# A change to a kernel

A Trainium2 kernel in raw Bass. Each change is traced through the code before it is run; then its result is given, and at the end why.

## The inputs

From the reference program:

~~~python
D_MODEL = 1024
BATCH = 1
SEQ = 256
DEPTH = 2
CHUNK = 64
Q_BLOCK = 128
N_MIXERS = 3
EPS = 1e-6
RET_HEADS = 4
RET_DK = D_MODEL
RET_DV = 2 * D_MODEL
RET_HK = RET_DK // RET_HEADS
RET_HV = RET_DV // RET_HEADS
RET_IN = 2 * RET_DK + 2 * RET_DV
ROPE_BASE = 10000.0
FOX_HEADS = 16
FOX_HD = 64
FOX_W = FOX_HEADS * FOX_HD
FOX_IN = 4 * FOX_W + FOX_HEADS
FOX_FORGET_BIAS = 2.0
GLA_HEADS = 4
GLA_DK = D_MODEL // 2
GLA_DV = D_MODEL
GLA_HK = GLA_DK // GLA_HEADS
GLA_HV = GLA_DV // GLA_HEADS
GLA_RANK = 16
GLA_TAU = 16.0
GLA_IN = 2 * GLA_DK + 2 * GLA_DV + GLA_RANK
MAX_POS_OFFSET = 100000
DEPTH_2 = 1
ATTN_WIDTH = D_MODEL // 2
ATTN_HEADS = 8
ATTN_HEAD_DIM = ATTN_WIDTH // ATTN_HEADS
DILATED_PAIRS = ((128, 1), (512, 4), (2048, 16))
ATTN_BLOCK = 128
ROPE_THETA = 10000.0
HGRN_WIDTH = D_MODEL - ATTN_WIDTH
HGRN_EXPAND = 128
HGRN_HEADS = HGRN_WIDTH // HGRN_EXPAND
HGRN_CHUNK = 16
MIX_WIDTH = ATTN_WIDTH + HGRN_WIDTH
NORM_EPS = 1e-6
_drawn_inputs = setup_inputs
def setup_inputs(seed=0):
    out = dict(first_inputs(seed))
    for name, value in second_inputs(seed + 1).items():
        if name != "x":
            out[name + "_2"] = value
    return out
def setup_inputs(seed=0):
    import zlib
    import numpy as np
    out = dict(_drawn_inputs(seed))
    spreads = {}
    factors = {'norm_g': 4.666,
     'fox_b_f': 3.889,
     'fox_q_gain': 8.0,
     'fox_k_gain': 8.0,
     'final_g': 4.754,
     'norm1_w_2': 4.29,
     'hgrn_norm_w_2': 6.869,
     'norm2_w_2': 4.286,
     'final_norm_w_2': 2.716}
    for name, (base, spread) in spreads.items():
        noise = np.random.default_rng([zlib.crc32(name.encode()), seed]).standard_normal(out[name].shape)
        drawn = base * np.exp(spread * noise) if base else spread * noise
        out[name] = __import__('jax').numpy.asarray(drawn.astype(out[name].dtype))
    for name, factor in factors.items():
        out[name] = (out[name] * factor).astype(out[name].dtype)
    return out
~~~

## The kernel

This version passes the check below. Parts that the changes do not touch are left out, as marked.

~~~python
from contextlib import ExitStack
import concourse.bass as bass
import numpy as np
from concourse import mybir
P = 128
D = 1024
S = 256
EPS = 1e-6
FF = 2816
NEG = -1.0e30
F32 = mybir.dt.float32
F32R = mybir.dt.float32r
# ... lines 13 to 66 left out
    def wait_ge(self, sem, n):
        if n > self.passed.get(id(sem), 0):
            self.passed[id(sem)] = n
            self.eng.wait_ge(sem, n)
NR, NH, UW = 8, 3, 1024
FIRST_FOX, AHEAD = 64, (42, 44, 46, 48)
def rows_of(W, c0, w, k0, nk):
    return W[k0 * P:(k0 + nk) * P, c0:c0 + w].rearrange("(k p) n -> p k n", p=P)
def weight_stream(mod_w, W0, ret_w_out, W1, fox_w_out, W2, w_out2, WG, w_down):
    def chunk(W, c0):
        return [("w", [(rows_of(W, c0, 512, k, 2), 0)], 512) for k in range(0, 8, 2)]
    def outer(W, nk, columns=(0, 1)):
        ks = list(range(0, nk, 2))
        front = [("w", [(rows_of(W, 512 * c, 512, k, 2), 0)], 512) for k in ks[:-2] for c in columns]
        return front + [("w", [(rows_of(W, c, 512, k, 2), 0)], 512) for c in (0, 512) for k in ks[-2:]]
    def mod(layer, k, c0):
        return ("mod", [(rows_of(mod_w[layer], c0, D, k, 1), 0)], D, layer, k, c0)
    out = []
    for k in range(0, 8, 2):
        out += [("w", [(rows_of(W0, 2048, 1024, k + i, 1), 0)], 1024) for i in range(2)]
        out.append(("w", [(rows_of(W0, 4096, 512, k, 2), 0)], 512))
    main = [u for c in range(4) for u in chunk(W0, 512 * c)]
    for c0 in (4096 + 512, 2048 + 1024, 4096 + 1024, 2048 + 1536, 4096 + 1536):
        main += chunk(W0, c0)
    main += outer(ret_w_out, 16, (1, 0))
    mods = [mod(1, k, c0) for k in range(8) for c0 in (0, D)] + [mod(0, k, 2 * D) for k in range(8)]
    after = (-1, 0, 1, 2, 3, 9, 11, 13, 16, 18, 20, 23, 25, 27, 30, 32, 34, 35, 36, 38, 39, 40, 41, 42)
    fox = [u for c in range(8) for u in chunk(W1, 512 * c)]
    for n in range(-1, len(main)):
        if n >= 0:
            out.append(main[n])
        out += [fox[j] + (FIRST_FOX + j,) for j in range(4) if AHEAD[j] == n]
        out += [mods[j] for j in range(24) if after[j] == n]
    for n, u in enumerate(fox):
        if n >= 4:
            out.append(u)
        if n == 3:
            out.append(("f", [(rows_of(W1, 4096, 16, 0, 8), 0)], 16))
        if 4 <= n < 20 and n % 2 == 0:
            out.append(mod(1, (n - 4) // 2, 2 * D))
    out += outer(fox_w_out, 8)
    for c in (4, 3, 0, 1, 2, 5, 6):
        out += chunk(W2, 512 * c)
    out += outer(w_out2, 8, (1, 0))
    for c in range(5):
        out += chunk(WG, 512 * c) + chunk(WG, FF + 512 * c)
    for k in range(0, 8, 2):
        out.append(("w", [(rows_of(WG, 2560, 256, k, 2), 0), (rows_of(WG, FF + 2560, 256, k, 2), 256)], 512))
    return out + outer(w_down, 22, (1, 0))
def attention_groups(h0s):
    out = []
    for h in h0s:
        out += [(0, (h, h + 2, h + 4, h + 6)), (0, (h + 1, h + 3, h + 5, h + 7))]
        out += [(1, (h + z, h + z + 2)) for z in (0, 1, 4, 5)]
    return out
def attention_steps(n, paired):
    return [[("flip", i - 1)] * (1 <= i <= n) + [("logits", i + z) for z in range(2)] * (i < n and i % 2 == 0)
# ... lines 124 to 130 stand in the diff
    with ExitStack() as ctx:
        def sb(name, shape, dt=F32):
            return ctx.enter_context(nc.sbuf_tensor(name, shape, dt))
        sig = Signals(lambda name: ctx.enter_context(nc.semaphore(name)))
        raw = sb("raw", [P, NR, UW])
        whi = sb("whi", [P, NH, UW], F32R)
        wlo = sb("wlo", [P, NH, UW], F32R)
        ahi = sb("ahi", [P, 30, S], F32R)
        alo = sb("alo", [P, 30, S], F32R)
        x = sb("x", [P, 2, D])
        acc = sb("acc", [P, 3 * D])
        gate = sb("gate", [P, 2, D])
        head = sb("head", [P, C_DEC])
        idf = head[:, C_ID:C_ID + 128]
        tri = head[:, C_TRI:C_TRI + 128]
        invf = head[:, C_INV:C_INV + 1]
        ones_r = sb("ones", [P, P], F32R)
        ones = ones_r[:, :].bitcast(F32)
        idb = sb("idb", [P, P], BF16)
        zmd = sb("zmd", [P, 2, P])
        rows = zmd[:, 0, :]
        cols = sb("cols", [P, 44])
        mbc = sb("mbc", [P, 16])
        mb1 = sb("mb1", [P, 8])
        cact = sb("cact", [P, 8])
        AB = sb("AB", [P, 2, 16])
        st = sb("st", [P, 80])
        with nc.sbuf_tensor("arena", [P, 13888], F32) as arena:
            pass
        arena_r = sb("arena_r", [P, 13888], F32R)
        rowc = sb("rowc", [8, P])
        n1f = sb("n1f", [P, 8])
        lbs = sb("lbs", [P, 2, 4])
        gains = sb("gains", [P, 2])
        selb = sb("selb", [P, 16], BF16)
        cparts = sb("cparts", [P, 2, 112], BF16)
        cumT = sb("cumT", [P, S], BF16)
        bf = sb("bf", [P, 16])
        fz = sb("fz", [P, 4, 32])
        spare = sb("spare", [P, 1])
        G = [ctx.enter_context(nc.psum_tensor(f"G{i}", [P, 512], F32)) for i in range(4)]
        T = [ctx.enter_context(nc.psum_tensor(f"T{i}", [P, 512], F32)) for i in range(4)]
        Z = G + T
        def region(at, n):
            assert at + n <= 13888
            return arena[:, at:at + n]
        def col(t, k):
            return t[:, k:k + 1]
        g_col = cols[:, 0:16].rearrange("p (a k) -> p a k", a=2)
        n1_col, n2_col, hn_col, lb_col = cols[:, 16:24], cols[:, 24:32], cols[:, 32:36], cols[:, 36:44]
        xn0 = region(0, 2048).rearrange("p (m d) -> p m d", m=2)
        macc = region(2048, 1024).rearrange("p (r a n) -> p r a n", r=2, a=2)
        tmp_r = region(3072, 256)
        tmp_k = region(3328, 256)
        posi = region(13312, 256).bitcast(I32)
# ... lines 186 to 188 left out
        group_of = {k: g for g, ks in enumerate(SUMMED) for k in ks}
        def columns_made(g):
            return sum(2 * len(ks) + 1 for ks in SUMMED[:g]) + len(SUMMED[g]) + 1
        def x0_made(k):
            g = group_of[k]
            return columns_made(g) + SUMMED[g].index(k) + 1
        def xT_made(k):
            return 4 + k // 2 + 1
        def mod_tile(g):
            n = P * len(SUMMED[g])
# ... lines 199 to 291 left out
        def _(e):
# ... lines 293 to 307 left out
            def products(u, m, accs, a0, first, last):
                on_.wait_ge(sig["used"], item_of[u] + 1)
                if first and accs[2] is not None:
                    on_.wait_ge(*accs[2][m])
                hi, lo = tiles_of(u)
                for k in range(2):
                    kt = a0 + k
                    on_.wait_ge(*ready[kt, m])
                    ah, al = ahi[:, kt, m * P:(m + 1) * P], alo[:, kt, m * P:(m + 1) * P]
                    wh, wl = hi[:, k * 512:(k + 1) * 512], lo[:, k * 512:(k + 1) * 512]
                    o = Z[accs[m]][:, :]
                    e.matmul(o, ah, wh, start=first and k == 0, stop=False)
                    e.matmul(o, ah, wl, start=False, stop=False)
                    done = e.matmul(o, al, wh, start=False, stop=last and k == 1)
                done.then_inc(sig["g"], 1)
                products_n[0] += 1
                done_at[u, m] = products_n[0]
# ... lines 325 to 345 left out
            def unit(u, accs, a0, first, last):
                for m in range(2):
                    products(u, m, accs, a0, first, last)
# ... lines 349 to 354 left out
            def keep_warm(n):
                on_.wait_ge(sig["ones"], 1)
                for _ in range(n):
                    e.matmul(T[3][:, :], warm[:, 0:P], warm, start=True, stop=True)
            keep_warm(9)
# ... lines 360 to 363 left out
            keep_warm(16)
# ... lines 365 to 374 left out
                    ready[slot + k0 + k, m] = (sig["x_split"], 4 * p + (2 + 2 * (k // 2) if n < 4 else 1 + k))
            def turn_x0(b):
                on_.wait_ge(sig["xn"], 2 if b < 2 else 4)
                transposes(G[b], [xn0[:, m, k * P:(k + 1) * P] for k in (2 * b, 2 * b + 1) for m in range(2)], "x0_turned")
            def own_rows(g, i, a):
                r0 = VECTOR_ROWS[g]
                o = sums_at(SUMMED[g][i], a)
                for r in range(r0, 8):
                    for c in range(0, P, 32):
                        e.matmul(o[c:c + 32, :], mod_tile(g)[:, a, r, i * P + c:i * P + c + 32], cact[:, r:r + 1].to_broadcast([P, 32]),
                                 start=i == 0 and a == 0 and r == r0, stop=False)
            def other_rows(g, i, a):
                on_.wait_ge(sig["macc"], g + 1)
                for c in range(0, P, 32):
                    d = e.matmul(sums_at(SUMMED[g][i], a)[c:c + 32, :], macc[:, g % 2, a, i * P + c:i * P + c + 32], ones[:, 0:32],
                                 start=False, stop=a == 1 and i == len(SUMMED[g]) - 1)
                return d
            def shift_scale(g):
                on_.wait_ge(sig["cact"], 1)
                on_.wait_ge(sig["ones"], 2)
                for i, n in mod_in[g]:
                    on_.wait_ge(sig[f"mod_in{i}"], n)
                for i in range(len(SUMMED[g])):
                    for a in range(2):
                        own_rows(g, i, a)
                for i in range(len(SUMMED[g])):
                    for a in range(2):
                        d = other_rows(g, i, a)
                d.then_inc(sig["sums"], 1)
                for k in SUMMED[g]:
                    for m in range(2):
                        ready[k, m] = (sig["x0"], k + 1)
            def rows_unit(u, k, columns=(0, 1)):
                on_.wait_ge(sig["used"], item_of[u] + 1)
                on_.wait_ge(*ready[k, 0])
                hi, lo = tiles_of(u)
                for c in columns:
                    wh, wl = hi[:, c * 512:(c + 1) * 512], lo[:, c * 512:(c + 1) * 512]
                    for m in range(2):
                        ah, al = ahi[:, k, m * P:(m + 1) * P], alo[:, k, m * P:(m + 1) * P]
                        o = G[2 * c + m][:, :]
                        e.matmul(o, ah, wh, start=k == 0, stop=False)
                        e.matmul(o, ah, wl, start=False, stop=False)
                        done = e.matmul(o, al, wh, start=False, stop=k == 7)
                    done.then_inc(sig["g"], 1)
                    products_n[0] += 1
                    done_at[u, c] = products_n[0]
            on_.wait_ge(sig["filled"], 1)
            on_.wait_ge(sig["rows_in"], 16 * 9)
            t = bank("rows", sig["rows_read"], 3)
            e.transpose(t[:, 0:P], rows[:, :], idf).then_inc(sig["rows_turned"], 1)
# ... lines 426 to 441 stand in the diff
                    rows_unit(u, k, (1,))
                else:
                    rows_unit(u, k)
# ... lines 445 to 453 stand in the diff
            ring[:] = [(sig["sg"], 1), (sig["sg"], 2), (sig["mod0"], columns_made(1)), (sig["mod0"], columns_made(4))]
            at[0] = 2
            def scores(h):
                on_.wait_ge(sig["rope"], 4 * h + 20)
                t = bank(("scores", h), sig["ST"], h + 1)
                for a in range(2):
                    e.matmul(t[:, 0:256], kT[:, 2 * h + a, 0:128], qT[:, 2 * h + a, :], start=a == 0, stop=a == 1)
                for a in range(2):
                    d = e.matmul(t[:, 256:384], kT[:, 2 * h + a, 128:256], qT[:, 2 * h + a, 128:256], start=a == 0, stop=a == 1)
                d.then_inc(sig["scores"], 1)
            u = 12
            for c in range(4):
                b = c % 2
                accs = pair(b)
                for k in range(4):
                    for z in range(2):
                        products_turned(u, z, accs, 2 * k, k == 0, k == 3)
                    u += 1
                    if c == 3 and k >= 2:
                        scores(k - 2)
                for z in range(2):
                    freed(b, z, "rope", 4 * (2 * c + z) + 2)
            def weigh(h):
                on_.wait_ge(sig["vh"], 2 * h + 2)
                on_.wait_ge(sig["ST"], h + 1)
                t = bank(("weigh", h, 0), sig["normed"], 2 * h + 1)
                e.matmul(t[:, :], ST[:, h, 0:128], vh[:, h % 2, 0, :], start=True, stop=True).then_inc(sig["weigh"], 1)
                t = bank(("weigh", h, 1), sig["normed"], 2 * h + 2)
                e.matmul(t[:, :], ST[:, h, 128:256], vh[:, h % 2, 0, :], start=True, stop=False)
                e.matmul(t[:, :], ST[:, h, 256:384], vh[:, h % 2, 1, :], start=False, stop=True).then_inc(sig["weigh"], 1)
            lefts = [0]
            def left(tiles, slot, sem, n, at_bank=None):
                on_.wait_ge(sig[sem], n)
                i = lefts[0] = lefts[0] + 1
                t = bank(("left", i), sig["left_lo"], i, at_bank)
                transposes(t, tiles, "left_turned")
                for k in range(2):
                    for m in range(2):
                        ready[slot + k, m] = (sig["left_lo"], i)
            def left_on(h, k):
                left([on[:, h % 2, m, (k + i) * P:(k + i + 1) * P] for i in range(2) for m in range(2)],
                     8 + 4 * h + k, "gated", 2 * h + 2)
            def after_ss(part):
                if part == 0:
                    on_.wait_ge(sig["used"], SS1 + 1)
                    bank("ss1", sig["mod1"], 2)
                t = T[bank_of["ss1"]]
                for j in range(4 * part, 4 * part + 4):
                    for c in range(0, P, 32):
                        d = e.matmul(t[c:c + 32, j:j + 1], acc[:, j * P + c:j * P + c + 32], ones[:, 0:1], start=True, stop=True)
                if part == 3:
# ... lines 505 to 537 left out
            for m in range(2):
                products(u + 1, m, (0, 1, None), 22, False, True)
                for i in range(2):
                    products(u + 2 + i, m, (2, 3, None), 20 + 2 * i, False, i == 1)
# ... lines 542 to 580 left out
            for m in range(2):
                for k in range(4):
                    products(u + k, m, accs, 2 * k, k == 0, k == 3)
# ... lines 584 to 767 left out
            for k in range(4):
                for m in range(2):
                    products(u, m, accs, 16 + 2 * k, k == 0, k == 3)
# ... lines 771 to 911 left out
            for m in range(2):
                products(u + 1, m, (0, 1, None), 20, False, True)
                products(u + 2, m, (2, 3, None), 18, False, False)
                if m == 0:
                    products(u + 3, m, (2, 3, None), 20, False, True)
# ... lines 917 to 935 left out
        def _(e):
# ... lines 937 to 974 left out
            def ring_to(u):
                while done[0] <= item_of[u]:
                    item()
            def root(o, ss, n, name, at_, act_name, act_n):
                ts(o, ss, 1.0 / n, EPS, ALU.mult, ALU.add, name)
                on_.wait_ge(sig[act_name], act_n)
                e.reciprocal(o, o).then_inc(sig[name], 1)
            e.memset(warm, 1.0).then_inc(sig["ones"], 1)
            on_.wait_ge(sig["id_in"], 16)
            ts(ones_r[:, :], idf, 0.0, 1.0, ALU.mult, ALU.add, "ones")
            mod_n = [0]
            def mod_sums(g, r0, r1):
                raw0, o = mod_tile(g), macc[:, g % 2, :, 0:P * len(SUMMED[g])]
                on_.wait_ge(sig["cact"], 1)
                on_.wait_ge(sig["sums"], max(g - 1, 0))
                for r in range(r0, r1):
                    i, n = mod_in[g][r // 4 if len(SUMMED[g]) > 1 else 0]
                    on_.wait_ge(sig[f"mod_in{i}"], n)
                    on_.wait_ge(sig["mod_sum"], mod_n[0] if r else 0)
                    a = raw0[:, :, r, :]
                    last = r == VECTOR_ROWS[g] - 1
                    mod_n[0] += not last
                    if r == 0:
                        ts(o, a, col(cact, 0), None, ALU.mult, None, "mod_sum")
                    else:
                        stt(o, a, col(cact, r), o, ALU.mult, ALU.add, "macc" if last else "mod_sum")
            def modulated(g):
                k, n = SUMMED[g][0], len(SUMMED[g])
                both = T[2 + k // 4][:, 64 * (k % 4):64 * (k % 4) + 64 * n].rearrange("p (k a n) -> p k a n", a=2, n=32)
                on_.wait_ge(sig["sums"], g + 1)
                on_.wait_ge(sig["columns"], 3)
                for i in range(n):
                    ts(AB[:, 0, k + i:k + i + 1], both[:, i, 1, 0:1], mb1[:, k + i:k + i + 1], g_col[:, 0, k + i:k + i + 1], ALU.add, ALU.mult, "mod0")
                tt(AB[:, 0, 8 + k:8 + k + n], both[:, :, 0, 0], mbc[:, k:k + n], ALU.add, "mod0")
            def x0_full(k):
                on_.wait_ge(sig["mod0"], columns_made(group_of[k]))
                on_.wait_ge(sig["xn"], xT_made(k))
                on_.wait_ge(sig["x0"], k - 3)
                ts(stage0[:, k % 4, :], xT[:, k, :], col(AB[:, 0, :], k), col(AB[:, 0, :], 8 + k), ALU.mult, ALU.add, "mod0")
            def x0_low(k):
                on_.wait_ge(sig["h_hi"], k + 1)
                on_.wait_ge(sig["mod0"], x0_made(k))
                tt(alo[:, k, :], stage0[:, k % 4, :], ahi[:, k, :].bitcast(F32), ALU.subtract, "x0")
            on_.wait_ge(sig["sq"], 2)
            ts(st[:, 0:2], st[:, 0:2], 1.0 / D, EPS, ALU.mult, ALU.add, "rms")
            on_.wait_ge(sig["rms_act"], 1)
            e.reciprocal(st[:, 0:2], st[:, 0:2]).then_inc(sig["rms"], 1)
            mod_sums(0, 0, 4)
            on_.wait_ge(sig["rows_turned"], 1)
            t = T[bank_of["rows"]]
            copy(cols[:, 0:44], t[:, 8:52], "columns")
            copy(mbc[:, :], t[:, 54:70], "columns")
            ts(mb1[:, :], t[:, 62:70], 1.0, None, ALU.add, None, "columns")
            mod_sums(0, 4, VECTOR_ROWS[0])
            copy(gains[:, 1:2], t[:, 53:54], "rows_read")
            ts(gains[:, 0:1], t[:, 52:53], 0.125, None, ALU.mult, None, "rows_read")
            on_.wait_ge(sig["columns"], 1)
            tt(n1f[:, :], t[:, 70:78], n1_col, ALU.mult, "rows_read")
            for g, us in enumerate(((0, 1, 2), (3, 4, 5), (6, 7, 8), (9,), (10, 11))):
# ... lines 1034 to 1044 stand in the diff
            ring_to(11)
            tt(lbs[:, 0, :], lb_col[:, 0:4], lb_col[:, 4:8], ALU.subtract, "rows_read")
            def x_split(n, slot, k0, m, stage, pairs=(0, 1)):
                p = SPLIT_ORDER.index(n)
                ms = slice(m * P, m * P + P)
                for z in pairs:
                    b = slot + k0 + 2 * z
                    on_.wait_ge(sig["x_act"], 2 * p + z + 1)
                    copy(ahi[:, b:b + 2, ms], stage[:, (2 * p + z) % 4, :, :], "x_split")
                    on_.wait_ge(sig["x_split"], 4 * p + 1 + 2 * z)
                    tt(alo[:, b:b + 2, ms], stage[:, (2 * p + z) % 4, :, :], ahi[:, b:b + 2, ms].bitcast(F32), ALU.subtract, "x_split")
            def x_low(n, slot, k0, m, scale):
                p = SPLIT_ORDER.index(n)
                t, ms = T[bank_of["x", n]], slice(m * P, m * P + P)
                on_.wait_ge(sig["x_act"], 2 * p + 2)
                for k in range(4):
                    b = slot + k0 + k
                    stt(alo[:, b, ms], t[:, k * P:(k + 1) * P], scale(k0 + k), ahi[:, b, ms].bitcast(F32), ALU.mult, ALU.subtract, "x_split")
            stage1 = acc[:, 2048:3072].rearrange("p (z n s) -> p z n s", z=4, n=2)
            def rope(n, src):
                on_.wait_ge(sig["sincos"], 2)
                on_.wait_ge(sig["rope"], 4 * n)
                A, B = (rot[:, i, :].rearrange("p (t n) -> p t n", t=2) for i in range(2))
                s = src[:, :].rearrange("p (t n) -> p t n", t=2)
                tt(A, s, bc(cs[:, 0, None, :], P, 2, S), ALU.mult, "rope")
                tt(B, s, bc(cs[:, 1, None, :], P, 2, S), ALU.mult, "rope")
                o = (qT, kT)[n // 4]
                b = 2 * (n % 4)
                on_.wait_ge(sig["rope"], 4 * n + 2)
                tt(o[:, b, :], A[:, 0, :], B[:, 1, :], ALU.subtract, "rope")
                tt(o[:, b + 1, :], B[:, 0, :], A[:, 1, :], ALU.add, "rope")
            def angles(part):
                BIG, PI = 12582912.0, 3.1415925
                if part == 0:
                    on_.wait_ge(sig["small_in"], 48)
                    copy(posf, posi, "posf")
                    on_.wait_ge(sig["small_in"], 48)
                    on_.wait_ge(sig["posf"], 1)
                    ts(tmp_r, posf, invf, None, ALU.mult, None, "angle")
                    on_.wait_ge(sig["angle"], 1)
                    ts(tmp_k, tmp_r, 1.0 / (2 * np.pi), BIG, ALU.mult, ALU.add, "angle")
                    on_.wait_ge(sig["angle"], 2)
                    ts(tmp_k, tmp_k, BIG, None, ALU.subtract, None, "angle")
                elif part == 1:
                    for i, step in enumerate((6.28125, 1014 * 2.0 ** -19, 2 * np.pi - 6.28125 - 1014 * 2.0 ** -19)):
                        on_.wait_ge(sig["angle"], 3 + i)
                        stt(tmp_r, tmp_k, -step, tmp_r, ALU.mult, ALU.add, "angle")
                else:
                    on_.wait_ge(sig["angle"], 6)
                    ts(tmp_k, tmp_r, np.pi / 2, -2 * np.pi, ALU.is_gt, ALU.mult, "angle")
                    on_.wait_ge(sig["angle"], 7)
                    stt(tmp_k, tmp_r, np.pi / 2, tmp_k, ALU.add, ALU.add, "angle")
# ... lines 1097 to 1247 left out
            for c in range(4):
# ... lines 1249 to 1263 left out
                if c == 0:
                    ring_to(u + 2)
                    on_.wait_ge(sig["forget_pe"], 2)
                    on_.wait_ge(sig["small_in"], 48)
# ... lines 1268 to 1647 left out
        def _(e):
# ... lines 1649 to 1659 left out
            def ring_to(u):
                while done[0] <= item_of[u]:
                    n = done[0]
                    done[0] += 1
                    if items[n][0] == "mod":
                        continue
                    on_.wait_ge(sig[f"raw{n % NR}"], landed[n])
                    if items[n][0] == "f":
                        act(narrow[:, :, 0, :], raw_tile(n).rearrange("p (k n) -> p k n", n=16), ACT.Copy, "narrow_hi")
                        continue
                    v = unit_of[n]
                    if v in own_tiles:
                        on_.wait_ge(sig["scores"], 4)
                        on_.wait_ge(sig["weigh"], 8)
                        on_.wait_ge(sig["ST"], 4)
                    elif before_it(v) is not None:
                        on_.wait_ge(sig["g"], done_at[before_it(v), 1])
                    act(tiles_of(v)[0], raw_tile(n), ACT.Copy, "hi")
            def x_act(n, stage, k0, f, scale, shift=None, halves=(0, 1)):
                p = SPLIT_ORDER.index(n)
                t = T[bank_of["x", n]]
                on_.wait_ge(sig["x_turned"], n + 1)
                for z in halves:
                    on_.wait_ge(sig["x_split"], 4 * (p - 2) + 3 + z)
                    for i in range(2):
                        k = 2 * z + i
                        act(stage[:, (2 * p + z) % 4, i, :], t[:, k * P:(k + 1) * P], f, "x_act" if i else None,
                            scale=scale(k0 + k), bias=shift(k0 + k) if shift else 0.0)
            def x_high(n, slot, k0, m, scale):
                p = SPLIT_ORDER.index(n)
                t, ms = T[bank_of["x", n]], slice(m * P, m * P + P)
                on_.wait_ge(sig["x_turned"], n + 1)
                for k in range(4):
                    act(ahi[:, slot + k0 + k, ms], t[:, k * P:(k + 1) * P], ACT.Copy, "x_act" if k % 2 else None, scale=scale(k0 + k))
            def sqrt_table():
                on_.wait_ge(sig["ones"], 2)
                act(spare[:, 0:1], ones[:, 0:1], ACT.Sqrt)
            lefts = [0]
            def left_high(slot):
                i = lefts[0] = lefts[0] + 1
                on_.wait_ge(sig["left_turned"], i)
                act(ahi[:, slot:slot + 2, :], T[bank_of["left", i]][:, :].rearrange("p (k n) -> p k n", k=2), ACT.Copy, "left_hi")
            e.dma_start(head[:, 0:128], consts[:, 0:128]).then_inc(sig["id_in"], 16)
            e.dma_start(rowc[:, :], c_in.rearrange("a (r n) -> (a r) n", n=P)).then_inc(sig["c_in"], 16)
            on_.wait_ge(sig["c_turned"], 1)
            act(cact[:, :], T[bank_of["c"]][:, 0:8], ACT.Silu, "cact")
            for m in range(2):
                on_.wait_ge(sig[f"x_in{m}"], 16)
                act(xn0[:, m, :], x[:, m, :], ACT.Square, "sq", accum=st[:, m:m + 1])
            on_.wait_ge(sig["rms"], 1)
            act(st[:, 0:2], st[:, 0:2], ACT.Sqrt, "rms_act")
            def normal(k0):
                on_.wait_ge(sig["rms"], 2)
                for m in range(2):
                    act(xn0[:, m, k0 * P:(k0 + 4) * P], x[:, m, k0 * P:(k0 + 4) * P], ACT.Copy, "xn", scale=col(st, m))
            def x0_copy(b):
                on_.wait_ge(sig["x0_turned"], b + 1)
                act(xT[:, 2 * b:2 * b + 2, :], G[b][:, :].rearrange("p (k n) -> p k n", k=2), ACT.Copy, "xn")
            def x0_high(k):
                on_.wait_ge(sig["mod0"], columns_made(group_of[k]))
                on_.wait_ge(sig["xn"], xT_made(k))
# ... lines 1721 to 1732 stand in the diff
                return lambda k: col(AB[:, layer, :], k)
            def mod_shift(layer):
                return lambda k: col(AB[:, layer, :], 8 + k)
            stage1 = acc[:, 2048:3072].rearrange("p (z n s) -> p z n s", z=4, n=2)
            def values_of(h, c, b):
                on_.wait_ge(sig["g"], c)
                on_.wait_ge(sig["weigh"], 2 * h - 2)
                for m in range(2):
                    act(vh[:, h % 2, m, :], G[2 * b + m][:, :], ACT.Copy, "vh")
            def gates_of(h, banks):
                for m in range(2):
                    on_.wait_ge(sig["gated"], 2 * h + m - 1)
                    act(sgr[:, m, :], banks[m][:, :], ACT.Silu, "sg")
            values_of(0, done_at[10, 0], 0)
            ring_to(13)
            values_of(1, done_at[10, 1], 1)
            on_.wait_ge(sig["g"], done_at[11, 1])
            gates_of(0, T[0:2])
            ring_to(14)
            on_.wait_ge(sig["x0"], 8)
            e.dma_start(dec, consts[:, C_DEC:C_DEC + 1536].rearrange("p (h n) -> p h n", h=4)).then_inc(sig["dec_in"], 16)
            u = 12
            for c in range(4):
                for k in range(4):
                    ring_to(u + 2)
                    u += 1
                    if c == 0 and k == 2:
                        on_.wait_ge(sig["rows_read"], 4)
                        act(lbs[:, 1, :], lbs[:, 0, :], ACT.Sigmoid, "lb", scale=-1.0)
                        on_.wait_ge(sig["lb"], 1)
                        act(lbs[:, 0, :], lbs[:, 0, :], ACT.Sigmoid, "lb")
                    elif c == 0 and k == 3:
                        on_.wait_ge(sig["angle"], 10)
                        act(cs[:, 0, :], tmp_k, ACT.Sin, "sincos")
                        act(cs[:, 1, :], tmp_r, ACT.Sin, "sincos")
            def weigh_roots(h):
                for m in range(2):
                    mv = st[:, 20 + 2 * m:22 + 2 * m]
                    on_.wait_ge(sig["weigh_dve"], 10 * h + 3 * m + 3)
                    act(mv[:, 1:2], mv[:, 1:2], ACT.Sqrt, "weigh_act")
            def normalise(h):
                for m in range(2):
                    on_.wait_ge(sig["weigh_dve"], 10 * h + 8 + 2 * m)
                    on_.wait_ge(sig["left_turned"], 2 * h - 2)
                    act(on[:, h % 2, m, :], T[bank_of["weigh", h, m]][:, :], ACT.Identity, "normed",
                        scale=st[:, 21 + 2 * m:22 + 2 * m], bias=st[:, 2 + m:3 + m])
            def chunk_of(between):
                nonlocal u
                for k in range(4):
                    ring_to(u + 2)
                    u += 1
# ... lines 1784 to 2063 left out
            e.dma_start(fn, final_nw.rearrange("(a n) -> a n", a=1).partition_broadcast(P).rearrange("p a n -> p (a n)")).then_inc(sig["fn_in"], 16)
# ... lines 2065 to 2082 left out
                on_.wait_ge(sig["rms2"], 3)
                on_.wait_ge(sig["hid"], 2 * c - 2)
                for m in range(2):
                    act(sgt[:, c % 2, m, 0:w], G[m][:, 0:w], ACT.Silu, "silu", scale=col(st, 72 + m))
                if c < 5:
                    for k in range(4):
                        ring_to(u + 2)
                        u += 1
            for n in range(18):
                ring_to(min(u + 2, len(item_of) - 1))
                u += 1
                if n == 0:
                    left_high(20)
            sqrt_table()
            ring_to(len(item_of) - 1)
            out_v = out[0].rearrange("(m p) d -> p m d", p=P)
            def normal_out(m, cs_):
                on_.wait_ge(sig["rms3"], 3 * m + 2)
                on_.wait_ge(sig["xf"], 2 * m + 1 + (cs_.stop > 512))
                act(xn1[:, m, cs_], xf[:, m, cs_], ACT.Copy, "out_act", scale=col(st, 72 + m))
                on_.wait_ge(sig["out_act"], m + 1)
                e.dma_start(out_v[:, m, cs_], xn1[:, m, cs_]).then_inc(sig["stored"], 16)
            square(0, 0, 3, 1)
            square(1, 0, 3, 2)
            root(0, 3)
            square(0, 1, 3, 3)
            normal_out(0, slice(512, 1024))
            for z in range(2):
                cs_ = slice(512 + 256 * z, 768 + 256 * z)
                on_.wait_ge(sig["res3"], 4 + z)
                act(xn1[:, 1, cs_], x[:, 1, cs_], ACT.Square, "sq3", accum=col(st, (74, 67)[z]))
            on_.wait_ge(sig["rms3"], 4)
            on_.wait_ge(sig["sq3"], 5)
            act(col(st, 73), col(st, 67), ACT.Sqrt, "rms3_act", scale=1.0 / D, bias=col(st, 79))
            normal_out(1, slice(0, 320))
        @block.gpsimd
        def _(e):
            on_ = Once(e)
            def fill(o, v, name):
                e.memset(o, v).then_inc(sig[name], 1)
            fill(rows[:, :], 0.0, "filled")
            on_.wait_ge(sig["filled"], 1)
            for o, a in ((rows[8:24, :], norm_g.rearrange("a (r n) -> (a r) n", n=P)),
                         (rows[54:70, :], mod_b[0:1, 0:2 * D].rearrange("a (r n) -> (a r) n", n=P)),
                         (rows[24:32, :], norm1_w.rearrange("a (r n) -> (a r) n", n=P)),
                         (rows[32:40, :], norm2_w.rearrange("a (r n) -> (a r) n", n=P)),
                         (rows[40:44, :], hgrn_nw.rearrange("a (r n) -> (a r) n", n=P)),
                         (rows[44:52, :], lb_logits.rearrange("a (r n) -> (a r) n", n=P)),
                         (rows[70:78, :], final_g.rearrange("(r n) -> r n", n=P)),
                         (rows[52:53, :].rearrange("p (a n) -> p a n", a=2), fox_q_gain.partition_broadcast(2).rearrange("a p n -> p a n")),
                         (rows[53:54, :].rearrange("p (a n) -> p a n", a=2), fox_k_gain.partition_broadcast(2).rearrange("a p n -> p a n"))):
# ... lines 2134 to 2141 stand in the diff
            e.dma_start(head[:, C_INV:C_INV + P], consts[:, C_INV:C_INV + P]).then_inc(sig["small_in"], 16)
# ... lines 2143 to 2148 stand in the diff
            on_.wait_ge(sig["head2_in"], 32)
            on_.wait_ge(sig["rows_turned"], 1)
            fill(zmd[:, 0, :], 0.0, "masks")
            e.tensor_copy(zmd[:, 1, :], head[:, C_MD:C_MD + P]).then_inc(sig["masks"], 1)
            e.tensor_copy(selb[:, :], head[:, C_SEL:C_SEL + 16]).then_inc(sig["masks"], 1)
            on_.wait_ge(sig["rope"], 32)
            fill(gate[:, 1, :], 0.0, "acc_zero")
            on_.wait_ge(sig["acc_zero"], 2)
            e.dma_start(gate[0:1, 1, :], mod_b[1:2, 2 * D:3 * D]).then_inc(sig["acc_in"], 16)
            on_.wait_ge(sig["weigh"], 8)
            on_.wait_ge(sig["left_turned"], 8)
            on_.wait_ge(sig["res0"], 8)
            fill(va[:, :, :, 64:65], 1.0, "v_one")
            on_.wait_ge(sig["fox_logits"], len(FOX))
            e.dma_start(fg, final_g.rearrange("(a n) -> a n", a=1).partition_broadcast(P).rearrange("p a n -> p (a n)")).then_inc(sig["mix_in"], 16)
            e.dma_start(lvl.rearrange("p l n -> p (l n)"), consts[:, C_LVL:C_LVL + 192]).then_inc(sig["mix_in"], 16)
            on_.wait_ge(sig["fox_flip"], len(FOX))
            on_.wait_ge(sig["fox_values"], len(FOX))
            for b in (0, 2):
                fill(SH[:, b, :, :], 0.0, "v_one")
            fill(vaw[:, :, :, 64:65], 1.0, "v_one")
        @block.sync
        def _(e):
            on_ = Once(e)
            def load_mod(g):
                n, o = P * len(SUMMED[g]), mod_tile(g)
                on_.wait_ge(sig["sums"], (0, 0, 1, 2, 2)[g])
                for part in range(len(SUMMED[g])):
                    r0, nr = 4 * part, 8 // len(SUMMED[g])
                    for a in range(2):
                        e.dma_start(o[:, a, r0:r0 + nr, :], rows_of(mod_w[0], D * a + P * SUMMED[g][0], n, r0, nr)).then_inc(sig[f"mod_in{mod_in[g][part][0]}"], 16)
            before = {0: 0, 3: 1, 6: 2, 9: 3, 10: 4}
            for m in range(2):
                e.dma_start(x[:, m, :], x_in[0, m * P:(m + 1) * P, :]).then_inc(sig[f"x_in{m}"], 16)
            for n, (_, srcs, w, *_) in enumerate(items):
                if n in before:
                    load_mod(before[n])
                t = raw_tile(n)
                if n >= NR:
                    on_.wait_ge(sig["used"], n - NR + 1)
                for src, at in srcs:
                    e.dma_start(t.rearrange("p (k n) -> p k n", n=w)[:, :, at:at + src.shape[2]], src).then_inc(sig[f"raw{n % NR}"], 16)
            out_v = out[0].rearrange("(m p) d -> p m d", p=P)
            on_.wait_ge(sig["out0"], 1)
            e.dma_start(out_v[:, 0, 0:512], xn1[:, 0, 0:512]).then_inc(sig["stored"], 16)
            on_.wait_ge(sig["out1"], 1)
            e.dma_start(out_v[:, 1, 320:1024], xn1[:, 1, 320:1024]).then_inc(sig["stored"], 16)
            on_.wait_ge(sig["stored"], 64)
_INS = ["x", "c", "positions", "mod_w", "mod_b", "norm_g", "ret_w_in", "ret_w_out", "fox_w_in", "fox_b_f",
        "fox_q_gain", "fox_k_gain", "fox_w_out", "final_g", "norm1_w_2", "w_in_2", "lb_logits_2",
        "hgrn_norm_w_2", "w_out_2", "norm2_w_2", "w_gate_up_2", "w_down_2", "final_norm_w_2"]
# ... lines 2200 to 2215 left out
~~~

## The check

Each version is built for the chip and then run in the instruction-level simulator with its race detector on. The run must end, and the outputs must be finite and agree with the reference within bounds. A version can fail by a data race, a semaphore race, a deadlock, NaN or inf, wrong values, a read of memory that it has not written, or a refusal by the build. The simulator fills memory that was never written with NaN and refuses most reads of bytes that still belong to an earlier tile. The race detector takes semaphore waits and drains, with what follows from them, as order. Queue order serves between TensorE's matmuls and transposes, except in the row-tile case below; on another engine it does not order a compute instruction's write after an earlier compute instruction's read, whatever the distance. It also counts as data races, when nothing orders them, two engines on one PSUM bank and 32-partition quadrant, reads included; two matmuls from different row tiles of one tiling mode into one bank and quadrant; and two Pool instructions in which different Q7 cores both read or both write the same 16 partitions, the cores being counted from each operand's start partition. A wait on an engine's compute instruction covers its earlier compute instructions. Most reads of SBUF or PSUM bytes last written under another tensor's name are refused, padding included.

## Change 1, to the kernel above

~~~diff
--- before.py
+++ after.py
@@ -124,7 +124,7 @@
             + ([("values", i - 3 + z) for z in range(2)] * (i >= 3 and i % 2 == 1) if paired else [("values", i - 2)] * (i >= 2)) for i in range(n + 2)]
 SPLIT_ORDER = list(range(12))
 SUMMED = [(0, 1), (2, 3), (4, 5), (6,), (7,)]
-VECTOR_ROWS = [5, 5, 5, 5, 5]
+VECTOR_ROWS = [5, 5, 5, 4, 3]
 def program(nc, x_in, c_in, pos_in, mod_w, mod_b, norm_g, ret_w_in, ret_w_out, fox_w_in, fox_b_f,
             fox_q_gain, fox_k_gain, fox_w_out, final_g, norm1_w, w_in2, lb_logits, hgrn_nw, w_out2,
             norm2_w, w_gate_up, w_down, final_nw, consts, out):
@@ -426,16 +426,17 @@
             turn_x0(0)
             turn_x0(1)
             keep_warm(3)
+            shift_scale(0)
             turn_x0(2)
             turn_x0(3)
             keep_warm(6)
-            shift_scale(0)
-            keep_warm(6)
-            on_.wait_ge(sig["xn"], 8)
+            on_.wait_ge(sig["xn"], 6)
             for k in range(8):
                 u = 3 * (k // 2) + k % 2
-                if k == 7:
-                    rows_unit(u, k)
+                if k == 0:
+                    rows_unit(u, k, (0,))
+                    on_.wait_ge(sig["xn"], 8)
+                    rows_unit(u, k, (1,))
                 elif k == 6:
                     rows_unit(u, k, (0,))
                     shift_scale(4)
@@ -445,9 +446,9 @@
                 if k % 2:
                     if k == 1:
                         on_.wait_ge(sig["rows_read"], 3)
-                    products(u + 1, 0, (4, 5, None), k - 1, k == 1, k == 7)
                     if k < 7:
                         shift_scale(k // 2 + 1)
+                    products(u + 1, 0, (4, 5, None), k - 1, k == 1, k == 7)
                     products(u + 1, 1, (4, 5, None), k - 1, k == 1, k == 7)
             for n in range(4):
                 g_free[n] = (sig["vh"], n + 1)
@@ -1034,11 +1035,15 @@
                 if g:
                     mod_sums(g, 0, 4)
                     mod_sums(g, 4, VECTOR_ROWS[g])
+                if g == 4:
+                    ring_to(us[0])
                 modulated(g)
                 for k in SUMMED[g]:
                     x0_full(k)
+                if g == 0:
+                    x0_low(0)
                 ring_to(us[0])
-                for k in SUMMED[g]:
+                for k in SUMMED[g][g == 0:]:
                     x0_low(k)
                 for u in us[1:]:
                     ring_to(u)
@@ -1721,12 +1726,15 @@
                 act(ahi[:, k, :], xT[:, k, :], ACT.Identity, "h_hi", scale=col(AB[:, 0, :], k), bias=col(AB[:, 0, :], 8 + k))
             normal(0)
             normal(4)
-            for b in range(4):
+            for b in range(2):
                 x0_copy(b)
             for g, us in enumerate(((0, 1, 2), (3, 4, 5), (6, 7, 8), (9,), (10, 11))):
                 ring_to(us[0])
                 for k in SUMMED[g]:
                     x0_high(k)
+                if g == 0:
+                    for b in range(2, 4):
+                        x0_copy(b)
                 ring_to(us[-1])
             ring_to(12)
             def mod_scale(layer):
@@ -2134,8 +2142,7 @@
                 e.dma_start(o, a).then_inc(sig["rows_in"], 16)
             fill(cparts[:, :, :], 0.0, "filled")
             fill(acc[:, :], 0.0, "acc_zero")
-            on_.wait_ge(sig["x0"], 8)
-            e.dma_start(posi, pos_in.partition_broadcast(P).rearrange("p a n -> p (a n)")).then_inc(sig["small_in"], 16)
+            on_.wait_ge(sig["mod0"], columns_made(2))
             e.dma_start(bf[:, :], fox_b_f.partition_broadcast(P).rearrange("p a n -> p (a n)")).then_inc(sig["small_in"], 16)
             on_.wait_ge(sig["id_in"], 16)
             e.tensor_copy(idb[:, :], idf).then_inc(sig["masks"], 1)
@@ -2143,6 +2150,8 @@
             on_.wait_ge(sig["acc_zero"], 1)
             e.dma_start(acc[0:1, 0:2 * D], mod_b[1:2, 0:2 * D]).then_inc(sig["acc_in"], 16)
             e.dma_start(acc[0:1, 2 * D:3 * D], mod_b[0:1, 2 * D:3 * D]).then_inc(sig["acc_in"], 16)
+            on_.wait_ge(sig["x0"], 8)
+            e.dma_start(posi, pos_in.partition_broadcast(P).rearrange("p a n -> p (a n)")).then_inc(sig["small_in"], 16)
             on_.wait_ge(sig["used"], 12)
             e.dma_start(head[:, C_MO:C_DEC], consts[:, C_MO:C_DEC]).then_inc(sig["head2_in"], 16)
             e.dma_start(head[:, C_TRI:C_TRI + P], consts[:, C_TRI:C_TRI + P]).then_inc(sig["head2_in"], 16)
~~~

### Trace

1. The hunks, in order:
   - `VECTOR_ROWS` becomes [5, 5, 5, 4, 3], which touches `macc`, semaphores "macc" and "mod_sum", and the row split in `own_rows`.
   - TensorE: `shift_scale(0)` moves before `turn_x0(2)` and `turn_x0(3)`. One `keep_warm(6)` goes. The "xn" wait becomes 6, and k = 0 is split into two column halves with "xn" 8 between them. k = 7 takes the plain path.
   - TensorE: `shift_scale(k // 2 + 1)` moves ahead of `products(u + 1, 0, ...)`.
   - VectorE: group 4 runs `ring_to(10)` before `modulated(4)`. Group 0 runs `x0_low(0)` before `ring_to(0)`.
   - ScalarE: `x0_copy(2)` and `x0_copy(3)` move behind `x0_high(0)` and `x0_high(1)`.
   - Pool: the wait on "x0" 8 and the `posi` load move down. A wait `columns_made(2)` stands in the old place.

2. `VECTOR_ROWS`, groups 0 to 2. The calls are `mod_sums(g, 0, 4)` and `mod_sums(g, 4, VECTOR_ROWS[g])`. With 5, rows 0..3 increment "mod_sum" and row 4 is `last` and increments "macc". TensorE takes rows 5, 6, 7 in `own_rows`. Eight rows are each counted once.

3. Group 3, value 4. The first call runs r = 0..3. Row 3 meets `last = r == VECTOR_ROWS[g] - 1` and increments "macc" to 4. The second call has `range(4, 4)`: its waits are already met and it issues no arithmetic. TensorE takes rows 4..7. This split holds.

4. Group 4, value 3. Does the first call stop at row 2? It is `mod_sums(g, 0, 4)` with a literal 4, so it runs r = 0, 1, 2, 3. The "mod_sum" count before group 4 is 4+4+4+3 = 15. Row 0 raises it to 16 and row 1 to 17. Row 2 is `last`: its `stt` increments "macc" to 5, and `mod_n` stays 17. Row 3 is then issued as well, not `last`: it asks again for "mod_sum" >= 17, which row 2 has already waited for, so `Once` emits no new wait, and it runs `stt(o, a, col(cact, r), o, ...)`. The second call, `range(4, 3)`, is empty.

5. What orders row 3 against row 2? Row 2's only increment is "macc" 5, and VectorE waits on no "macc" value there. Row 3 reads and rewrites `macc[:, 0, :, 0:128]` right behind row 2's write of the same bytes. The Trainium skill's page on VectorE states that the pipeline drain does not make a same-engine read-after-write safe without a semaphore. That pair is therefore unordered.

6. What orders row 3 against TensorE? `other_rows(4, ...)` does `on_.wait_ge(sig["macc"], g + 1)`, that is 5, which row 2 supplies. It then reads `macc[:, g % 2, a, ...]` with g % 2 = 0, the bytes that row 3 is writing. Nothing on TensorE waits for row 3's "mod_sum" 18 before these matmuls. `shift_scale(4)` sits between the halves of k = 6, whose `ready[6, 0]` is "x0" 7 from `x0_low(6)`, issued before group 4's `mod_sums`. So a VectorE write and a TensorE read of one SBUF region are unordered.

7. Values too: TensorE's `own_rows(4, ...)` has `r0 = VECTOR_ROWS[g]` = 3 and multiplies rows 3..7. If row 3's VectorE result lands before the read, row 3 is counted twice in the shift and scale of columns 896..1023. If it lands after, the sum happens to be right. The result depends on timing, on top of the missing order.

8. The TensorE move of `shift_scale(0)`: it writes T[2] columns 0..127, while the later `keep_warm(6)` writes T[3], so its sums survive. It needs "macc" 1, which `mod_sums(0, 4, 5)` gives after "rows_turned", a transpose issued earlier on TensorE. No cycle forms there.

9. G banks: `rows_unit(0, 0, (0,))` writes G[0] and G[1]. "xn" 6 means 4 from `normal` plus `x0_copy(0)` and `x0_copy(1)`, which read exactly those banks. "xn" 8 comes before the `(1,)` half writes G[2] and G[3]. ScalarE reaches those copies after `x0_high(1)`, which depends on `shift_scale(0)`, already issued. The order closes with `on_.wait_ge(sig["xn"], 8)`.

10. `shift_scale(1)` before `products(2, 0, ...)`: it writes T[2], which `modulated(0)` reads. `rows_unit(0, 0)` has waited "x0" 1, and `x0_low(0)` follows `modulated(0)` on VectorE, even in its new place. Group 1's `mod_sums` comes after `ring_to(2)` and needs no `products(2)`. The later groups follow the same pattern: "x0" 5 stands ahead of `shift_scale(3)` and "x0" 7 ahead of `shift_scale(4)`, both in T[3].

11. `ring_to(10)` ahead of `modulated(4)`: ScalarE also runs `ring_to(10)` before `x0_high(7)`, and the "macc" 5 for `shift_scale(4)` is issued earlier. With three slots, unit 10 follows unit 7, whose `rows_unit(7, 5)` precedes `shift_scale(3)`. The helper `item()` is left out; no cycle shows in the printed lines.

12. Pool: "small_in" still totals 48 from three loads, and every printed wait on it asks for 48, so the new issue order of `bf`, `C_INV` and `posi` changes no meaning. `posi` keeps its "x0" 8 wait. The two loads into `acc` still follow `acc_zero` 1. "mod0" 13 is reached by group 2 on VectorE, which the printed lines do not make depend on Pool's later work.

13. Weighing: the literal 4 in `mod_sums(g, 0, 4)` against `VECTOR_ROWS[4] = 3` issues an extra accumulation after the signalling one. It is present in the program on every schedule, unordered both against row 2 and against the reads by TensorE. The doubled row is a possible consequence that the output comparison would see later. The forecast is a data race on `macc` in group 4.

Verdict before the run: it fails with a data race (chance of passing: 4 in 100).

### Result

The version failed with a data race.

~~~text
RaceCondition: Single-core race (core 0)
READ(arena) without proper synchronization with prior op WRITE(arena) which is DVE instruction #67, but this READ is only synchronized with DVE instructions through #66.
Prior Instruction I-4607 : DVE TensorScalarPtr wait:S[mod_sum]>=17 out=[dt.float32@arena_set+2048:[[13888, 128], [256, 2], [1, 128]]] in=[dt.float32@arena_set+9984:[[13888, 128], [1024, 2], [1, 128]], dt.float32@cact_set+2:[[8, 128], [1, 1]], dt.float32@arena_set+2048:[[13888, 128], [256, 2], [1, 128]]] op0=AluOpType.mult reverse0=False op1=AluOpType.add reverse1=False apply_transpose=False is_tensor_scalar_addr=False is_scalar_tensor_tensor=True is_tensor_tensor_scan=False negate_second_output=False  update:S[macc]++1
Current Instruction I-4608 : DVE TensorScalarPtr out=[dt.float32@arena_set+2048:[[13888, 128], [256, 2], [1, 128]]] in=[dt.float32@arena_set+10112:[[13888, 128], [1024, 2], [1, 128]], dt.float32@cact_set+3:[[8, 128], [1, 1]], dt.float32@arena_set+2048:[[13888, 128], [256, 2], [1, 128]]] op0=AluOpType.mult reverse0=False op1=AluOpType.add reverse1=False apply_transpose=False is_tensor_scalar_addr=False is_scalar_tensor_tensor=True is_tensor_tensor_scan=False negate_second_output=False  update:S[mod_sum]++1
~~~

## Trying a fix

Steps 4 and 5 found it. Row 2 is I-4607 (DVE #67, `cact_set+2`, "macc"); extra row 3 is I-4608 (`cact_set+3`), covered only through #66. The vector call must end at `VECTOR_ROWS[g]`; a wait alone would leave row 3 counted twice. Group 0's literal 4 is harmless at 5.

~~~diff
--- before.py
+++ after.py
@@ -1034,6 +1034,5 @@
             for g, us in enumerate(((0, 1, 2), (3, 4, 5), (6, 7, 8), (9,), (10, 11))):
                 if g:
-                    mod_sums(g, 0, 4)
-                    mod_sums(g, 4, VECTOR_ROWS[g])
+                    mod_sums(g, 0, VECTOR_ROWS[g])
                 if g == 4:
                     ring_to(us[0])
~~~

Group 4 now issues rows 0, 1 and 2 only, so the "macc" 5 increment is its last write and TensorE adds rows 3 to 7 once. "mod_sum" ends at 17, and every wait on it follows `mod_n`. Groups 1 to 3 keep their instructions. The remaining risk is a second fault behind the first, in the moved `posi` load, the ring order or left-out lines; the printed waits for these look complete. Chance of passing: 86 in 100.

The patched version passed the check.

The run confirms that ending the vector call at `VECTOR_ROWS[g]` clears the race on `macc`; the patched version was not run on a chip. It cures the fault and gives up nothing of the change. "a wait alone would leave row 3 counted twice" is too firm: "macc" 5 comes from row 2, so the read may come before row 3. `mod_sums(0, 0, 4)` needs the same bound if `VECTOR_ROWS[0]` falls below 4.

## Why change 1 failed

An increment covers only the work issued up to it, so the iteration flagged `last` must be the last one issued. Here the flag follows `VECTOR_ROWS[g]` while the loop's end was a literal 4. In the kernel before the change every entry was 5, so the last row was row 4, which the second call issued, and no row came after it.

A chip would be exposed too: the Trainium skill's VectorE page says the drain does not make a same-engine read-after-write safe.

The trace in hindsight. The forecast was right. Step 4 decided it, and step 5 named the very pair the message reports. The wait on 17 in the message confirms the recount in step 4.

Steps 6 and 7 named a second fault, the read by `other_rows` and the possible double count. The message does not show it, but it has the same source, and the patched version lacks it because row 3 is no longer issued on VectorE for group 4.

The pass also settles, for the simulator, the doubts closed in steps 8 to 12. Step 11 rested partly on the left-out `item()`.

To carry over. When a change makes a split count vary per group, check every literal loop bound beside it against the smallest value: an iteration past the one flagged `last` runs after the signal, and with no wait on it.
